# Splitting the last MLP down-projection and its final norm into two 256-column halves, and sharing the previous group's final norm across engines

A Trainium2 kernel in raw Bass for eight cores, reviewed for correctness before it was run.

## The reference

~~~python
import jax, jax.numpy as jnp
from jax import lax
import numpy as np
D_MODEL = 1024
BATCH = 8
SEQ = 2048
DEPTH = 1
MLA_HEADS = 8
MLA_NOPE = 64
MLA_ROPE = 32
MLA_V = 64
Q_LORA = 384
KV_LORA = 256
ROPE_THETA = 10000.0
SWA_HEADS = 8
SWA_KV_HEADS = 2
SWA_HEAD_DIM = 64
WINDOW = 128
Q_BLOCK = 128
D_FF = 4 * D_MODEL
EPS = 1e-6
MIX_WIDTH = MLA_HEADS * MLA_V + SWA_HEADS * SWA_HEAD_DIM
SWA_Q_COLS = SWA_HEADS * SWA_HEAD_DIM
SWA_KV_COLS = SWA_KV_HEADS * SWA_HEAD_DIM
IN_COLS = Q_LORA + KV_LORA + MLA_ROPE + SWA_Q_COLS + 2 * SWA_KV_COLS
N_MOD = 6
kernel_name = "hybrid_mla_swa_sink_alibi_sqrelu_adaln"
def rmsnorm(x, g):
    xf = x.astype(jnp.float32)
    y = xf * lax.rsqrt(jnp.mean(xf * xf, axis=-1, keepdims=True) + EPS)
    return (y * g.astype(jnp.float32)).astype(x.dtype)
def rope(x, pos):
    r = x.shape[-1]
    freqs = ROPE_THETA ** (-jnp.arange(0, r, 2, dtype=jnp.float32) / r)
    ang = pos[:, None] * freqs[None, :]
    cos = jnp.cos(ang)[None, :, None, :]
    sin = jnp.sin(ang)[None, :, None, :]
    xf = x.astype(jnp.float32)
    x1, x2 = xf[..., : r // 2], xf[..., r // 2:]
    out = jnp.concatenate([x1 * cos - x2 * sin, x1 * sin + x2 * cos], axis=-1)
    return out.astype(x.dtype)
def alibi_slopes(n):
    return jnp.asarray([2.0 ** (-8.0 * (h + 1) / n) for h in range(n)], dtype=jnp.float32)
def mla_group(q_lat, kv_lat, k_rope, g_qa, w_qb, g_kva, w_kvb):
    b, s, _ = q_lat.shape
    q = jnp.einsum('bsr,rhd->bshd', rmsnorm(q_lat, g_qa), w_qb)
    kv = jnp.einsum('bsr,rhd->bshd', rmsnorm(kv_lat, g_kva), w_kvb)
    pos = jnp.arange(s, dtype=jnp.float32)
    q_nope = q[..., :MLA_NOPE]
    q_pe = rope(q[..., MLA_NOPE:], pos)
    k_nope = kv[..., :MLA_NOPE]
    v = kv[..., MLA_NOPE:]
    k_pe = rope(k_rope[:, :, None, :], pos)[:, :, 0, :]
    scale = (MLA_NOPE + MLA_ROPE) ** -0.5
    nb = s // Q_BLOCK
    qn_b = q_nope.reshape(b, nb, Q_BLOCK, MLA_HEADS, MLA_NOPE).transpose(1, 0, 2, 3, 4)
    qp_b = q_pe.reshape(b, nb, Q_BLOCK, MLA_HEADS, MLA_ROPE).transpose(1, 0, 2, 3, 4)
    kpos = jnp.arange(s)
    def block(args):
        i, qn, qp = args
        sc = (jnp.einsum('bqhd,bkhd->bhqk', qn, k_nope).astype(jnp.float32)
              + jnp.einsum('bqhd,bkd->bhqk', qp, k_pe).astype(jnp.float32)) * scale
        qpos = i * Q_BLOCK + jnp.arange(Q_BLOCK)
        causal = kpos[None, :] <= qpos[:, None]
        sc = jnp.where(causal[None, None], sc, -jnp.inf)
        p = jax.nn.softmax(sc, axis=-1).astype(v.dtype)
        return jnp.einsum('bhqk,bkhd->bqhd', p, v)
    out = lax.map(block, (jnp.arange(nb), qn_b, qp_b))
    return out.transpose(1, 0, 2, 3, 4).reshape(b, s, MLA_HEADS * MLA_V)
def swa_group(q, k, v, sinks):
    b, s, _ = q.shape
    nb = s // Q_BLOCK
    grp = SWA_HEADS // SWA_KV_HEADS
    qb = q.reshape(b, nb, Q_BLOCK, SWA_KV_HEADS, grp, SWA_HEAD_DIM)
    kb = k.reshape(b, nb, Q_BLOCK, SWA_KV_HEADS, SWA_HEAD_DIM)
    vb = v.reshape(b, nb, Q_BLOCK, SWA_KV_HEADS, SWA_HEAD_DIM)
    zpad = jnp.zeros_like(kb[:, :1])
    kw = jnp.concatenate([jnp.concatenate([zpad, kb[:, :-1]], axis=1), kb], axis=2)
    vw = jnp.concatenate([jnp.concatenate([zpad, vb[:, :-1]], axis=1), vb], axis=2)
    sc = jnp.einsum('bnqkgd,bnjkd->bnkgqj', qb, kw).astype(jnp.float32) * (SWA_HEAD_DIM ** -0.5)
    qi = jnp.arange(Q_BLOCK)[:, None] + Q_BLOCK
    kj = jnp.arange(2 * Q_BLOCK)[None, :]
    dist = qi - kj
    blk = jnp.arange(nb)
    valid = ((dist >= 0) & (dist < WINDOW))[None] & ((blk[:, None, None] > 0) | (kj[None] >= Q_BLOCK))
    slopes = alibi_slopes(SWA_HEADS).reshape(SWA_KV_HEADS, grp)
    sc = sc - slopes[:, :, None, None] * dist.astype(jnp.float32)[None, None]
    sc = jnp.where(valid[None, :, None, None], sc, -jnp.inf)
    sink = jnp.broadcast_to(sinks.astype(jnp.float32).reshape(1, 1, SWA_KV_HEADS, grp, 1, 1),
                            sc.shape[:-1] + (1,))
    p = jax.nn.softmax(jnp.concatenate([sc, sink], axis=-1), axis=-1)[..., :-1]
    out = jnp.einsum('bnkgqj,bnjkd->bnqkgd', p.astype(v.dtype), vw)
    return out.reshape(b, s, SWA_Q_COLS)
def setup_inputs(seed: int = 0) -> dict:
    key = jax.random.key(seed)
    ks = jax.random.split(key, 20)
    n = jax.random.normal
    f32 = jnp.float32
    return {
        "x": n(ks[0], (BATCH, SEQ, D_MODEL), f32),
        "c": n(ks[1], (BATCH, D_MODEL), f32),
        "w_ada": n(ks[2], (DEPTH, D_MODEL, N_MOD * D_MODEL), f32) * D_MODEL ** -0.5,
        "b_ada": n(ks[3], (DEPTH, N_MOD * D_MODEL), f32) * 0.02,
        "norm_mix_g": 1.0 + 0.05 * n(ks[4], (DEPTH, D_MODEL), f32),
        "w_in": n(ks[5], (DEPTH, D_MODEL, IN_COLS), f32) * D_MODEL ** -0.5,
        "g_qa": 1.0 + 0.05 * n(ks[6], (DEPTH, Q_LORA), f32),
        "w_qb": n(ks[7], (DEPTH, Q_LORA, MLA_HEADS, MLA_NOPE + MLA_ROPE), f32) * Q_LORA ** -0.5,
        "g_kva": 1.0 + 0.05 * n(ks[8], (DEPTH, KV_LORA), f32),
        "w_kvb": n(ks[9], (DEPTH, KV_LORA, MLA_HEADS, MLA_NOPE + MLA_V), f32) * KV_LORA ** -0.5,
        "sinks": 0.5 * n(ks[10], (DEPTH, SWA_HEADS), f32),
        "w_o": n(ks[11], (DEPTH, MIX_WIDTH, D_MODEL), f32) * MIX_WIDTH ** -0.5,
        "norm_mlp_g": 1.0 + 0.05 * n(ks[12], (DEPTH, D_MODEL), f32),
        "w_up": n(ks[13], (DEPTH, D_MODEL, D_FF), f32) * D_MODEL ** -0.5,
        "w_down": n(ks[14], (DEPTH, D_FF, D_MODEL), f32) * D_FF ** -0.5,
        "final_g": 1.0 + 0.05 * n(ks[15], (D_MODEL,), f32),
    }
def reference(x, c, w_ada, b_ada, norm_mix_g, w_in, g_qa, w_qb, g_kva, w_kvb, sinks,
              w_o, norm_mlp_g, w_up, w_down, final_g):
    o1 = Q_LORA
    o2 = o1 + KV_LORA
    o3 = o2 + MLA_ROPE
    o4 = o3 + SWA_Q_COLS
    o5 = o4 + SWA_KV_COLS
    silu_c = jax.nn.silu(c)
    for l in range(DEPTH):
        mod = jnp.einsum('bd,de->be', silu_c, w_ada[l]) + b_ada[l]
        sh1, sc1, g1, sh2, sc2, g2 = jnp.split(mod[:, None, :], N_MOD, axis=-1)
        h = rmsnorm(x, norm_mix_g[l]) * (1.0 + sc1) + sh1
        proj = jnp.einsum('bsd,de->bse', h, w_in[l])
        y_mla = mla_group(proj[..., :o1], proj[..., o1:o2], proj[..., o2:o3],
                          g_qa[l], w_qb[l], g_kva[l], w_kvb[l])
        y_swa = swa_group(proj[..., o3:o4], proj[..., o4:o5], proj[..., o5:], sinks[l])
        mix = jnp.concatenate([y_mla, y_swa], axis=-1)
        x = x + g1 * jnp.einsum('bse,ed->bsd', mix, w_o[l])
        h = rmsnorm(x, norm_mlp_g[l]) * (1.0 + sc2) + sh2
        u = jnp.square(jax.nn.relu(jnp.einsum('bsd,df->bsf', h, w_up[l])))
        x = x + g2 * jnp.einsum('bsf,fd->bsd', u, w_down[l])
    return rmsnorm(x, final_g)
~~~

## The kernel before

This version passed the check below.

Parts that the change does not touch are left out, as marked.

~~~python
import numpy as np
import concourse.bass as bass
import concourse.mybir as mybir
from concourse.bass_utils import run_bass_kernel_spmd
from contextlib import ExitStack
F32 = mybir.dt.float32
BF16 = mybir.dt.bfloat16
ALU = mybir.AluOpType
AF = mybir.ActivationFunctionType
T = 2048
D = 1024
NT = 16
KC = 8
NG = 4
EPS = 1e-6
NEG = -1.0e6
PH_ALL = "sa012x3yce"
def _sz(dt):
    return 2 if dt == BF16 else 4
class Alloc:
    def __init__(self, name, lo, hi, phases):
        self.name, self.lo, self.hi, self.phases = name, lo, hi, phases
        self.bufs = []
        self.overl = []
class Buf:
    __slots__ = ("name", "alloc", "w", "r", "dsem", "dcnt")
    def __init__(self, name, alloc=None):
        self.name, self.alloc = name, alloc
        self.w = None
# ... lines 30 to 44 left out
class Sched:
    ENGS = ["pe", "act", "dve", "pool", "sp"]
# ... lines 47 to 74 left out
    def op(self, eng, fn, r=(), w=()):
# ... lines 76 to 78 left out
        return o
    def dma(self, q, fn, key, r=(), w=()):
        o = Op(q, fn)
        o.dma = True
# ... lines 83 to 88 left out
    def emit(self, nc, es, block, handles):
        sem_budget = [0]
        def newsem(name):
            sem_budget[0] += 1
            return es.enter_context(nc.semaphore(name))
# ... lines 94 to 159 left out
class Arena:
    def __init__(self, nbytes, plan):
        self.nbytes, self.plan = nbytes, plan
        self.allocs = []
        self.t = None
    def alloc(self, name, nbytes, phases):
        nbytes = (nbytes + 63) // 64 * 64
        lo = self.plan[name] if self.plan is not None else 0
# ... lines 168 to 223 left out
SBUF_BYTES = 207 * 1024
def build_program(plan=None):
    nc = bass.Bass("TRN2", target_bir_lowering=False)
    S = Sched()
    AR = Arena(SBUF_BYTES, plan)
    def din(name, shape, dt=F32):
        return nc.dram_tensor(name, list(shape), dt, kind="ExternalInput").ap()
# ... lines 231 to 244 left out
    out_d = nc.dram_tensor("out", [NG * 128, KC * 512], F32, kind="ExternalOutput").ap()
    es = ExitStack()
    with es:
        AR.t = es.enter_context(nc.sbuf_tensor("arena", [128, AR.nbytes // 2], BF16))
        PS = es.enter_context(nc.psum_tensor("ps", [128, 8, 512], F32))
        bankb = [Buf(f"bank{i}") for i in range(8)]
        def bk(i, rows=None, cols=None):
            r0, r1 = rows if rows else (0, 128)
            c0, c1 = cols if cols else (0, 512)
# ... lines 254 to 269 left out
        CCOL, BADA, GQKV, SINK = COLS[:, 0:8], COLS[:, 8:56], COLS[:, 80:85], COLS[:, 88:96]
        GCOLS = COLS[:, 56:80].rearrange("p (a b) -> p a b", a=3, b=8)
# ... lines 272 to 359 left out
        NQ = 10
# ... lines 361 to 382 left out
        NSQ = 6
# ... lines 384 to 399 left out
        TK = [LATF[:, i, :] for i in range(2)]
# ... lines 401 to 421 left out
        PSTR = AR.nbytes // 2
# ... lines 423 to 433 left out
        def bcast_row(d_ap, n):
            return bass.AP(tensor=d_ap.tensor, offset=d_ap.offset, ap=[[0, 128], [1, n]])
        def mm(bank, rows, cols, lhsT, rhs, start, stop, r):
            S.op("pe", lambda h: h.matmul(bk(bank, rows, cols), lhsT=lhsT, rhs=rhs, start=start, stop=stop),
                 r=r, w=[bankb[bank]])
# ... lines 439 to 484 left out
        class Rot:
            def __init__(self, banks):
                self.banks, self.i = banks, 0
            def next(self):
                b = self.banks[self.i % len(self.banks)]
                self.i += 1
# ... lines 491 to 569 left out
        def a_streams(G, rot):
# ... lines 571 to 610 left out
            def kv_norm():
                for m in range(2):
                    S.op("dve", lambda h, m=m: h.scalar_tensor_tensor(out=KVN[:, m, :], in0=LATF[:, m, :], scalar=GQKV[:, 3 + m:4 + m],
                                                                      in1=RR[0], op0=ALU.mult, op1=ALU.mult),
                         r=[bLF[m], bRR[0], bCOLS], w=[bKN[m]])
            def q_norm():
                S.op("dve", lambda h: h.tensor_tensor(out=CSX, in0=CSX, in1=RR[1], op=ALU.mult),
                     r=[bCSX, bRR[1]], w=[bCSX])
            def rope_after(b):
                for i in range(2):
                    r0 = 64 + 32 * i
                    S.op("dve", lambda h, i=i, r0=r0: h.scalar_tensor_tensor(
                        out=TK[i][64:96, :], in0=bk(b, (r0, r0 + 32)), scalar=BCOL[r0:r0 + 32, 10:11], in1=CSX[r0:r0 + 32, :],
                        op0=ALU.add, op1=ALU.mult), r=[bankb[b], bCSX, bBCOL], w=[bTK[i]])
            def rope_add():
                for i in range(2):
                    r0 = 64 + 32 * i
                    S.op("dve", lambda h, r0=r0: h.tensor_tensor(out=KPE[r0:r0 + 32, :], in0=TK[0][64:96, :],
                                                                in1=TK[1][64:96, :], op=ALU.add),
                         r=bTK, w=[bKPE])
            def rope_copy(h0):
# ... lines 632 to 634 left out
            def k_after(hp):
                def f(b):
                    for half in range(2):
                        hh = 2 * hp + half
                        copy_on("dve" if half and G > 0 else "act", K_[G][0:64, hh, :], bk(b, (half * 64, half * 64 + 64)),
                                [bankb[b]], [bK[G][hh][0]])
                return f
            def v_after(t):
                def f(b):
                    copy_on("dve", v_tile_out(t), bk(b).rearrange("p (a b c) -> p a b c", a=4, b=2, c=64),
                            [bankb[b]], [bV[G][t % 4]])
                return f
            def q_after(hh):
                qs = (G * 8 + hh) % NQ
                def f(b):
                    S.op("dve", lambda h: h.tensor_tensor(out=QG[qs], in0=bk(b), in1=CSX, op=ALU.mult),
                         r=[bankb[b], bCSX], w=[bQG[qs]])
                return f
            def v_ones():
                S.op("pool", lambda h: h.memset(rap(V_E0[G] + 64, [[192, 16], [1, 64]]), 1.0), w=[bVones[G]])
            HT, bHT = HTG[min(G, 1)], bHTG[min(G, 1)]
            lats = [it(proj(rot, m, lat_after(m), G)) for m in range(5)]
# ... lines 657 to 668 left out
        def run_items(items):
            for _, f, _ in items:
                f()
        S.dma("sp", lambda h: h.dma_start(out=COLS, in_=cols_d), bCOLS, w=[bCOLS])
        S.op("dve", lambda h: h.memset(EPSC, EPS), w=[bEPS])
        S.op("dve", lambda h: h.memset(ONESB, 1.0), w=[bONES])
        S.op("act", lambda h: h.activation(out=SILU, in_=CCOL, func=AF.Silu), r=[bCOLS], w=[bSILU])
        S.op("act", lambda h: h.activation(out=SK8, in_=SINK, func=AF.Exp), r=[bCOLS], w=[bSK8])
        for hh in range(8):
            kv, g = hh // 4, hh % 4
            S.op("dve", lambda h, hh=hh, kv=kv, g=g: h.tensor_scalar(
                out=ESK[kv * 64:kv * 64 + 64, g * 128:(g + 1) * 128], in0=ONESB[kv * 64:kv * 64 + 64, :],
                scalar1=SK8[kv * 64:kv * 64 + 64, hh:hh + 1], scalar2=None, op0=ALU.mult),
                 r=[bSK8, bONES], w=[bESK])
        x_dma(0)
        csx_load(0)
        first = [4, 5, 6, 7, 0, 1, 2, 3]
        def win_dma(blk):
            S.dma("pool", lambda h: h.dma_start(out=WIN[blk].rearrange("p a b -> p (a b)"),
                                                in_=win_d[blk * 128:(blk + 1) * 128, :]), bWIN[blk], w=[bWIN[blk]])
        for i in range(4):
            ada_dma(first[i], (i + 2) % 8)
        for blk in (0, 1, 2, 3, 4):
            win_dma(blk)
        S.dma("pool", lambda h: h.dma_start(out=WINR.rearrange("p a b -> p (a b)"), in_=winr_d), bWINR, w=[bWINR])
        for i in range(4, 8):
            ada_dma(first[i], (i + 2) % 8)
        win_dma(5)
        S.dma("pool", lambda h: h.dma_start(out=WKV.rearrange("p a b -> p (a b)"), in_=wkv_d), bWKV, w=[bWKV])
        S.dma("pool", lambda h: h.dma_start(out=WQB.rearrange("p a b -> p (a b)"), in_=wqb_d), bWQB, w=[bWQB])
        S.dma("pool", lambda h: h.dma_start(out=IDENTB, in_=identf_d), bIDENT, w=[bIDENT])
        S.dma("pool", lambda h: h.dma_start(out=TRI, in_=tri_d), bTRI, w=[bTRI])
        for blk in (6, 7, 8, 9, 10):
            win_dma(blk)
        S.dma("pool", lambda h: h.dma_start(out=SMASK.rearrange("p a b c -> p (a b c)"), in_=smask_d), bSM, w=[bSM])
        S.op("pool", lambda h: h.memset(rap(SWV_E0 + 64, [[192, 16], [1, 64]]), 1.0), w=[bSWVones])
        rot0 = Rot([2, 3, 4, 5, 6, 7])
        for k in range(8):
            x_square(k)
        for i in range(4):
            for f in ada_items(first[i], (i + 2) % 8, i % 2):
                f()
            if i == 1:
                for k in range(8):
                    x_sum(k, 2)
        S.op("dve", lambda h: h.scalar_tensor_tensor(out=GC1, in0=MODCOL[:, 8:16], scalar=1.0, in1=GCOLS[:, 0, :],
                                                     op0=ALU.add, op1=ALU.mult),
             r=bMOD[4:8] + [bCOLS], w=[bGC1])
        for k in range(8):
            x_scale(k, 0)
# ... lines 719 to 725 left out
        for i in range(4, 8):
            for f in ada_items(first[i], (i + 2) % 8, i % 2):
                f()
        sh = MODCOL[:, 0:8]
        S.op("dve", lambda h: h.tensor_copy(out=SHC[:, :, 0], in_=sh), r=bMOD[0:4], w=[bSHC])
        S.op("dve", lambda h: h.tensor_tensor(out=SHL, in0=sh, in1=SHC[:, :, 0], op=ALU.subtract), r=bMOD[0:4] + [bSHC], w=[bSHL])
        S.op("dve", lambda h: h.tensor_copy(out=SHC[:, :, 1], in_=SHL), r=[bSHL], w=[bSHC])
        def bias_cols(blks, bank):
            for m in blks:
                for k in range(8):
                    if m == 10:
                        mm(bank, (64, 128), (20, 22), WINR[:, k, :], SHC[:, k, :], k == 0, k == 7, [bWINR, bSHC])
                    else:
                        mm(bank, None, (2 * m, 2 * m + 2), WIN[m][:, k, :], SHC[:, k, :], k == 0, k == 7, [bWIN[m], bSHC])
            m0, n = blks[0], len(blks)
            p0 = 64 if m0 == 10 else 0
            S.op("dve", lambda h: h.tensor_copy(out=BTMP[p0:128, m0:m0 + n, :], in_=bk(bank, (p0, 128), (2 * m0, 2 * m0 + 2 * n)).rearrange(
                "p (a b) -> p a b", a=n, b=2)), r=[bankb[bank]], w=[bBTMP])
            S.op("dve", lambda h: h.tensor_tensor(out=BCOL[p0:128, m0:m0 + n], in0=BTMP[p0:128, m0:m0 + n, 0],
                                                  in1=BTMP[p0:128, m0:m0 + n, 1], op=ALU.add), r=[bBTMP], w=[bBCOL])
        bias_cols([0, 1, 2, 3, 4], 0)
        bias_cols([10], 1)
        S.op("dve", lambda h: h.tensor_tensor(out=BCOL[:, 12:15], in0=BCOL[:, 2:5], in1=GQKV[:, 0:3], op=ALU.mult),
             r=[bBCOL, bCOLS], w=[bBCOL])
        for f in held[:5]:
            f()
# ... lines 752 to 757 left out
        for k in range(8):
            for i, col in enumerate((MODCOL, SHL)):
                S.op("pool", lambda h, k=k, i=i, col=col: h.tensor_scalar(
                    out=SHB[:, i, k, :], in0=ONESB, scalar1=col[:, k:k + 1], scalar2=None, op0=ALU.mult),
                     r=bMOD[0:4] + [bSHL, bONES], w=[bSHB])
        swk_, swq_, swv_ = swa_streams(0, rot0)
        for part in rope[:2] + [swk_]:
# ... lines 765 to 769 left out
        def bias_v(bank):
            for k in range(8):
                for i in range(2):
                    mm(bank, None, (0, 128), SHB[:, i, k, :], WIN[10][:, k, :], k == 0 and i == 0, k == 7 and i == 1,
                       [bSHB, bWIN[10]])
            S.op("dve", lambda h: h.tensor_copy(out=BIASV, in_=bk(bank, None, (0, 128))), r=[bankb[bank]], w=[bBIASV])
        ada_dma(8, 0)
        ada_dma(9, 1)
        MLA_SCALE = float(96 ** -0.5)
        SWA_SCALE = 0.125
        SPAIRS = [(0, 1), (2, 3)]
        OBANKS = [4, 5]
        LAG = 2
        ctr = {"sp": 0, "pt": 0, "ob": 0, "nl": 0}
        class Unit:
            first = False
            last = False
        def mla_units(G, hh):
            units = []
# ... lines 789 to 809 left out
            for u in units:
                u.kind, u.G, u.h, u.ob = "mla", G, hh, ob
            units[0].first = True
            units[-1].last = True
            return units
        def emit_scores(u):
            u.pair = SPAIRS[ctr["sp"] % 2]
            ctr["sp"] += 1
            if u.kind == "mla":
                qs = (u.G * 8 + u.h) % NQ
                opened = set()
                for (idx, j, c0, c1, q0) in u.sc:
                    b = u.pair[idx]
                    last = not u.msk and idx not in opened
                    S.op("pe", lambda h, j=j, c0=c0, c1=c1, q0=q0, b=b, st=(idx not in opened), last=last: h.matmul(
                        bk(b, None, (c0, c1)), lhsT=K_[j // 4][:, u.h, (j % 4) * 128:(j % 4 + 1) * 128],
                        rhs=QG[qs][:, q0:q0 + c1 - c0], start=st, stop=last, skip_group_check=True),
                         r=bK[j // 4][u.h] + [bQG[qs]], w=[bankb[b]])
                    opened.add(idx)
                for (idx, c0, c1) in u.msk:
                    b = u.pair[idx]
                    S.op("pe", lambda h, b=b, c0=c0, c1=c1: h.matmul(bk(b, None, (c0, c1)), lhsT=IDENTB, rhs=TRI[:, 0:c1 - c0],
                                                                     start=False, stop=True, skip_group_check=True),
                         r=[bIDENT, bTRI], w=[bankb[b]])
            else:
                n, kv = u.n, u.kv
                r0, r1 = kv * 64, kv * 64 + 64
                qv = SWQ[r0:r1, n % 4, :, :].rearrange("p a b -> p (a b)")
                for idx in ((0, 1) if n > 0 else (1,)):
                    tkt = n - 1 + idx
                    b = u.pair[idx]
                    mm(b, None, None, SWK[r0:r1, tkt * 128:(tkt + 1) * 128], qv, True, False, [bSWK[tkt // 4]] + bSWQ)
                    mm(b, None, None, IDENTB, SMASK[:, idx, kv, :], False, True, [bIDENT, bSM])
        def emit_exp(u):
            u.pt = p = ctr["pt"] % 3
            ctr["pt"] += 1
            if u.kind == "mla":
                i0, i1, c0, c1 = u.exp
                sc = MLA_SCALE
            else:
                i0, i1, c0, c1 = (0 if u.n > 0 else 1), 2, 0, 512
                sc = SWA_SCALE
            b0 = u.pair[0]
            if i1 - i0 == 2:
                S.op("act", lambda h: h.activation(out=PT[p][:, :, c0:c1], in_=PS[:, b0:b0 + 2, c0:c1], func=AF.Exp, scale=sc),
                     r=[bankb[b0], bankb[b0 + 1]], w=[bPT[p]])
            else:
                S.op("act", lambda h: h.activation(out=PT[p][:, i0, c0:c1], in_=bk(b0 + i0, None, (c0, c1)), func=AF.Exp, scale=sc),
                     r=[bankb[b0 + i0]], w=[bPT[p]])
        def norm_pair(nl, out_ap, in_num, in_ld, w):
            S.op("act", lambda h: h.activation(out=LD[nl], in_=LD[nl], func=AF.Exp, scale=-1.0), r=bLD[nl], w=bLD[nl])
            S.op("pool", lambda h: h.tensor_tensor(out=out_ap, in0=in_num, in1=in_ld, op=ALU.mult),
                 r=bNUM[nl] + bLD[nl], w=w)
        def emit_pv(u):
            p, ob = u.pt, u.ob
            if u.kind == "mla":
                for i, (j, idx, c0, c1, q0) in enumerate(u.pv):
                    S.op("pe", lambda h, j=j, idx=idx, c0=c0, c1=c1, q0=q0, st=u.first and i == 0,
                         sp_=u.last and i == len(u.pv) - 1: h.matmul(
                             bk(ob, None, (q0, q0 + c1 - c0)), lhsT=vaug(j, u.h), rhs=PT[p][:, idx, c0:c1], start=st, stop=sp_,
                             skip_group_check=True),
                         r=[bV[j // 4][j % 4], bVones[j // 4], bPT[p]], w=[bankb[ob]])
                if not u.last:
                    return
                odd = u.h % 2
# ... lines 875 to 878 left out
                u_dn = (0, 64) if odd else (64, 128)
                S.op("dve", lambda h: h.tensor_copy(out=NUM[nl][u_lo[0]:u_lo[1], :], in_=bk(ob, u_lo)),
                     r=[bankb[ob]], w=[bNUM[nl][odd]])
                def later():
                    S.op("act", lambda h: h.activation(out=LD[nl][u_lo[0]:u_lo[1], :], in_=bk(ob, u_dn), func=AF.Ln),
                         r=[bankb[ob]], w=[bLD[nl][odd]])
                    if odd:
                        hp = u.h // 2
                        norm_pair(nl, MIXT[u.G][:, hp, :], NUM[nl], LD[nl], [bMIXT[u.G][hp]])
                deferred.append(later)
            else:
                n, kv = u.n, u.kv
                idxs = (0, 1) if n > 0 else (1,)
                for ii, idx in enumerate(idxs):
                    tkt = n - 1 + idx
                    mm(ob, None, None, swvaug(tkt, kv), PT[p][:, idx, :], ii == 0, ii == len(idxs) - 1,
                       [bSWV[tkt], bSWVones, bPT[p]])
                if kv == 0:
# ... lines 897 to 899 left out
                dn = (0, 64) if kv else (64, 128)
                S.op("dve", lambda h: h.tensor_tensor(out=LD[nl][o[0]:o[1], :], in0=bk(ob, dn), in1=ESK[o[0]:o[1], :], op=ALU.add),
                     r=[bankb[ob], bESK], w=[bLD[nl][kv]])
                S.op("dve", lambda h: h.tensor_copy(out=NUM[nl][o[0]:o[1], :], in_=bk(ob, o)),
                     r=[bankb[ob]], w=[bNUM[nl][kv]])
                def later():
                    S.op("act", lambda h: h.activation(out=LD[nl], in_=LD[nl], func=AF.Ln), r=bLD[nl], w=bLD[nl])
                    q4 = lambda v: v.rearrange("p (g q) -> p g q", g=4, q=128)
                    norm_pair(nl, MIXT[u.G][:, 4:8, (n % 4) * 128:(n % 4 + 1) * 128], q4(NUM[nl]), q4(LD[nl]),
# ... lines 909 to 911 left out
        def load_up(q):
            s_ = q % 2
            for i in range(2):
                S.dma("pool", lambda h, i=i: h.dma_start(
                    out=WUP[s_][:, 4 * i:4 * i + 4, :].rearrange("p a b -> p (a b)"),
                    in_=wup_d[q * 128:(q + 1) * 128, i * 4096:(i + 1) * 4096]), bWUP[s_], w=[bWUP[s_]] if i == 0 else [])
        def load_down(q):
            s_ = q % 2
            for i in range(2):
                S.dma("pool", lambda h, i=i: h.dma_start(
                    out=WDN[s_][:, 4 * i:4 * i + 4, :].rearrange("p a b -> p (a b)"),
                    in_=wdn_d[q * 128:(q + 1) * 128, i * 4096:(i + 1) * 4096]), bWDN[s_], w=[bWDN[s_]] if i == 0 else [])
        def load_pass(q):
            load_up(q)
# ... lines 926 to 934 left out
        def pop():
            c, f, tag = filler.pop(0)
            f()
            if tag:
                done.add(tag)
            return c
        def fill(c):
            budget[0] += c
            while filler and budget[0] >= filler[0][0]:
                budget[0] -= pop()
        def need(tag):
            while tag not in done:
                pop()
                budget[0] = 0.0
        def push_unit(u, c):
# ... lines 950 to 953 left out
            pending.append(u)
            if len(pending) > LAG:
                emit_pv(pending.pop(0))
            fill(c / 2)
# ... lines 958 to 960 left out
        def x1_dma(G):
            S.dma("sp", lambda h: h.dma_start(out=X1T[G].rearrange("p a b -> p (a b)"), in_=xt_d[G * 128:(G + 1) * 128, :]),
                  bX1D[G], w=[bX1D[G]] + bX1[G])
        def flat(ls):
            return [x for l in ls for x in l]
        def spread(pe, side):
            out, n, m, d = [], len(pe), len(side), 0
            for i, x in enumerate(pe):
                out.append(x)
                while d < m and (d + 1) * n <= (i + 1) * m:
                    out.append(side[d])
                    d += 1
            return out + side[d:]
        scale_items = [(3.5, lambda k=k: x_scale(k), None) for k in range(8)]
        done |= {("qp", 0, 0), ("qp", 0, 1)} | {("qp", g, h_) for g in range(1, NG) for h_ in range(8)}
        sq2 = {}
        sq2_ctr = [0]
        def square_of(G, k, eng="act", tree=False):
            s = sq2_ctr[0] % NSQ2
            sq2_ctr[0] += 1
            sq2[(G, k)] = s
            if eng == "act":
                S.op("act", lambda h: h.activation(out=SQ2[s], in_=X1T[G][:, k, :], func=AF.Square), r=[bX1[G][k]], w=[bSQ2[s]])
            else:
                S.op("pool", lambda h: h.tensor_tensor(out=SQ2[s], in0=X1T[G][:, k, :], in1=X1T[G][:, k, :], op=ALU.mult),
                     r=[bX1[G][k]], w=[bSQ2[s]])
            if tree:
                s0 = sq2[(G, max(k - 1, 0))]
                pool_sum(ACC2, bACC2, [SQ2[s0], SQ2[s]], [bSQ2[s0], bSQ2[s]], k, 8)
        def wo_items(G, rot, eng):
            mix = [([bMIXT[G][c]] if c < 4 else bMIXT[G][4]) for c in range(8)]
            items = []
            for fb in range(8):
                def after(b, fb=fb):
                    S.op("dve", lambda h: h.scalar_tensor_tensor(
                        out=X1T[G][:, fb, :], in0=bk(b), scalar=MODCOL[:, 16 + fb:17 + fb], in1=X1T[G][:, fb, :],
                        op0=ALU.mult, op1=ALU.add), r=[bankb[b], bMOD[8 + fb // 2], bX1D[G], bX1[G][fb]], w=[bX1[G][fb]])
                    square_of(G, fb, eng, tree=True)
                items += it(group(rot, None, None, [(WO[:, c, fb * 128:(fb + 1) * 128], MIXT[G][:, c, :], mix[c] + [bWO])
                                                    for c in range(8)], after))
            return items
        def c_wo(G, between=()):
            for i, (_, f, _) in enumerate(wo_items(G, rotC, "act")):
                if i % 8 == 0 and 3 <= i // 8 < 3 + len(between):
                    between[i // 8 - 3]()
                f()
        def adas(a, b):
            return [ada_stream(n2, rotB) for n2 in range(a, b)]
        for G in range(NG):
            swap = [(0.0, lambda G=G: csx_load(G + 1), None)]
            xnext = [(0.0, lambda G=G: x_dma(G + 2), None)] if G + 2 < NG else []
            scales = [[x] for x in scale_items]
            if G == 0:
                bq = [(5.0, lambda: bias_cols([6, 7, 8, 9], rotB.next()), None)]
                bv = [(5.0, lambda: bias_v(rotB.next()), None)]
                sq = [[x] for x in square_items]
                groups = [qp[2], qp[3]] + spread([bq, swq_[0]], sq[:4]) + spread([swq_[1], swq_[2]], sq[4:])
                groups += [x_sum_stream(rotB)] + spread([swq_[3], bv] + swv_ + qp[4:], scales) + [swap, xnext]
            else:
                k_, q_, v_ = swa_streams(G, rotB)
                groups = [swap] + [k_] + q_ + v_
                if G + 1 < NG:
                    groups += spread([[]] * 3, scales) + [xnext]
            if G + 1 < NG:
                lats, kvstat, kr, rope, qstat, kp, vp, qp = a_streams(G + 1, rotB)
                body = lats + [kvstat, kr, qstat] + rope
# ... lines 1027 to 1035 left out
            else:
                filler += flat(groups[1:])
                S.dma("pool", lambda h: h.dma_start(out=WO.rearrange("p a b -> p (a b)"), in_=wo_d), bWO, w=[bWO])
                x1_dma(0)
                filler.append((0.0, lambda: x1_dma(1), None))
                filler += wo_items(0, rotB, "pool")
            order = []
            for hp in range(4):
                for hh in (2 * hp, 2 * hp + 1):
                    order += mla_units(G, hh)
                ns = [hp] if 0 < G < NG - 1 else [[], [0], [1], [2, 3]][hp]
                for n_ in ns:
                    for kv in range(2):
# ... lines 1049 to 1052 left out
                        order.append(u)
            left = len(order)
            for u in order:
                need(("swa", u.n) if u.kind == "swa" else ("qp", G, u.h))
# ... lines 1057 to 1060 left out
        while pending:
            emit_pv(pending.pop(0))
            run_deferred()
        S.op("dve", lambda h: h.scalar_tensor_tensor(out=GC2, in0=MODCOL[:, 32:40], scalar=1.0, in1=GCOLS[:, 1, :],
                                                     op0=ALU.add, op1=ALU.mult), r=bMOD[16:20] + [bCOLS], w=[bGC2])
        for g in range(2, NG):
            x1_dma(g)
        load_pass(0)
        rotC = Rot([0, 1, 2, 3])
        rotS = Rot([4, 5])
        def sums(G, tree=False):
            b = rotS.next()
            for k in ((7,) if tree else range(8)):
                s = sq2[(G, k)]
                mm(b, None, None, ONESB, SQ2[s], tree or k == 0, k == 7, [bONES, bSQ2[s]])
            rstd_rows(b, RX2, bRX2, D)
        tmp_ctr = [0]
        def in_parts(first, one, n):
            def turn(i):
                if i == 0:
                    first()
                else:
                    for k in range((i - 1) * 8 // n, i * 8 // n):
                        one(k)
            return [lambda i=i: turn(i) for i in range(n + 1)]
        def c_norm(G):
            def one(k):
                t_ = tmp_ctr[0] % 3
                tmp_ctr[0] += 1
                S.op("dve", lambda h: h.scalar_tensor_tensor(
                    out=TMP[t_], in0=X1T[G][:, k, :], scalar=GC2[:, k:k + 1], in1=RX2, op0=ALU.mult, op1=ALU.mult),
                     r=[bX1[G][k], bGC2, bRX2], w=[bTMP[t_]])
                S.op("act", lambda h: h.activation(out=H2T[G][:, k, :], in_=TMP[t_], func=AF.Identity,
                                                   bias=MODCOL[:, 24 + k:25 + k]),
                     r=[bTMP[t_], bMOD[12 + k // 2]], w=[bH2[G][k]])
            return in_parts(lambda: sums(G, True), one, 4)
        rotU = Rot([0, 1, 2, 3])
        rotD = Rot([4, 5, 6, 7])
        rt_ctr = [0]
        def mlp_up(q, G):
            s_, us = q % 2, (q * 4 + G) % 2
            for fc in range(8):
                b = rotU.next()
                for k in range(8):
                    mm(b, None, None, WUP[s_][:, k, fc * 128:(fc + 1) * 128], H2T[G][:, k, :], k == 0, k == 7,
                       [bWUP[s_], bH2[G][k]])
                rs = rt_ctr[0] % 3
                rt_ctr[0] += 1
                S.op("act", lambda h, b=b, rs=rs: h.activation(out=TMP[rs], in_=bk(b), func=AF.Relu), r=[bankb[b]], w=[bTMP[rs]])
                S.op("act", lambda h, rs=rs, fc=fc: h.activation(out=UT[us][:, fc, :], in_=TMP[rs], func=AF.Square),
                     r=[bTMP[rs]], w=[bUT[us][fc]])
        def mlp_down(q, G, between=()):
            s_, us = q % 2, (q * 4 + G) % 2
            for fb in range(8):
                if 3 <= fb < 3 + len(between):
                    between[fb - 3]()
                b = rotD.next()
                for fc in range(8):
                    mm(b, None, None, WDN[s_][:, fc, fb * 128:(fb + 1) * 128], UT[us][:, fc, :], fc == 0, fc == 7,
                       [bWDN[s_], bUT[us][fc]])
                S.op("dve", lambda h, b=b, fb=fb: h.scalar_tensor_tensor(
                    out=X1T[G][:, fb, :], in0=bk(b), scalar=MODCOL[:, 40 + fb:41 + fb], in1=X1T[G][:, fb, :],
                    op0=ALU.mult, op1=ALU.add), r=[bankb[b], bMOD[20 + fb // 2], bX1[G][fb]], w=[bX1[G][fb]])
                if q == 3:
                    square_of(G, fb, tree=G < NG - 1)
                    if G == NG - 1 and fb % 3 == 2:
                        S.op("act", lambda h, fb=fb: h.activation(out=X1T[G][:, fb, :], in_=X1T[G][:, fb, :], func=AF.Copy,
                                                                  scale=GCOLS[:, 2, fb:fb + 1]),
                             r=[bX1[G][fb], bCOLS], w=[bX1[G][fb]])
        def final(G):
            last = G == NG - 1
            def one(k):
                if last and k % 3 == 2:
                    S.op("pool", lambda h: h.tensor_tensor(out=X1T[G][:, k, :], in0=X1T[G][:, k, :], in1=RX2, op=ALU.mult),
                         r=[bX1[G][k], bRX2], w=[bX1[G][k]])
                else:
                    S.op("dve", lambda h: h.scalar_tensor_tensor(
                        out=X1T[G][:, k, :], in0=X1T[G][:, k, :], scalar=GCOLS[:, 2, k:k + 1], in1=RX2, op0=ALU.mult, op1=ALU.mult),
                         r=[bX1[G][k], bCOLS, bRX2], w=[bX1[G][k]])
                k0 = k if last else k - 1
                if last or k % 2:
                    od = S.dma("sp", lambda h: h.dma_start(
                        out=out_d[G * 128:(G + 1) * 128, k0 * 512:(k + 1) * 512],
                        in_=X1T[G][:, k0:k + 1, :].rearrange("p a b -> p (a b)")), bX1[G][k], r=bX1[G][k0:k + 1])
                    S.final.append(od)
            return in_parts(lambda: sums(G, not last), one, 4)
        for G in range(1, NG):
            c_wo(G, c_norm(G - 1))
        load_pass(1)
        mlp_up(0, 0)
        for f in c_norm(NG - 1):
            f()
        seq = [(q, G) for q in range(4) for G in range(NG)]
        for i, (q, G) in enumerate(seq):
            if i + 1 < len(seq):
                mlp_up(*seq[i + 1])
            mlp_down(q, G, final(G - 1) if q == 3 and G > 0 else ())
            if G == NG - 1 and q + 2 < 4:
                load_pass(q + 2)
        for f in final(NG - 1):
            f()
        block = es.enter_context(nc.Block())
        S.emit(nc, es, block, None)
    return nc
def _host_consts():
    identf = np.eye(128, dtype=np.float32)
    i = np.arange(32)
    freqs = 10000.0 ** (-(i % 16).astype(np.float64) / 16.0)
    ang = freqs[:, None] * np.arange(T, dtype=np.float64)[None, :]
    sgn = np.where(i < 16, -1.0, 1.0)[:, None]
    csx = np.concatenate([np.ones((64, T)), np.cos(ang), np.sin(ang) * sgn], axis=0).astype(np.float32)
    tk = np.arange(128)[:, None]
    tq = np.arange(128)[None, :]
    tri = np.where(tk <= tq, 0.0, NEG)
    tri = np.concatenate([tri, tri], axis=1).astype(np.float32)
    smask = np.zeros((128, 2, 2, 4, 128), dtype=np.float32)
    for kv in range(2):
        for g in range(4):
            h = kv * 4 + g
            slope = 2.0 ** (-(h + 1))
            d_own = (tq - tk).astype(np.float64)
            d_prev = (128 + tq - tk).astype(np.float64)
            smask[:, 1, kv, g, :] = np.where(tk <= tq, -slope * d_own * 8.0, NEG)
            smask[:, 0, kv, g, :] = np.where(tk > tq, -slope * d_prev * 8.0, NEG)
    return identf, csx, tri, smask.reshape(128, 2048)
def _tiles(w, nblk, bc):
    c = w.shape[0] // 128
    return np.ascontiguousarray(w.reshape(c, 128, nblk, bc).transpose(2, 1, 0, 3).reshape(nblk * 128, c * bc))
_NC_CACHE = {}
def kernel(x, c, w_ada, b_ada, norm_mix_g, w_in, g_qa, w_qb, g_kva, w_kvb, sinks,
           w_o, norm_mlp_g, w_up, w_down, final_g):
    f = lambda a: np.ascontiguousarray(np.asarray(a, dtype=np.float32))
    x, c = f(x), f(c)
    w_in0 = f(w_in)[0]
    o3 = 672
    swq = w_in0[:, o3:o3 + 512].reshape(D, 2, 4, 64).transpose(0, 2, 1, 3).reshape(D, 512)
    kr = w_in0[:, 640:672]
    win_l = np.concatenate([w_in0[:, 384:640], w_in0[:, 0:384], w_in0[:, o3 + 512:o3 + 640], swq, w_in0[:, o3 + 640:1440]], axis=1)
    winr_l = np.concatenate([kr, kr[:, 16:32], kr[:, 0:16]], axis=1)
    wqb0 = f(w_qb)[0]
    wqb_l = np.concatenate([wqb0[:, :, 0:96], wqb0[:, :, 80:96], wqb0[:, :, 64:80]], axis=2).reshape(384, 1024)
    wkvb0 = f(w_kvb)[0]
    wkv_l = np.concatenate([wkvb0[:, :, 0:64].reshape(256, 512), wkvb0[:, :, 64:128].reshape(256, 512)], axis=1)
    wo0 = f(w_o)[0]
    wo_swa = wo0[512:].reshape(2, 4, 64, D).transpose(1, 0, 2, 3).reshape(512, D)
    wo_l = np.concatenate([wo0[:512], wo_swa], axis=0)
    wdn_l = f(w_down)[0].reshape(4, 8, 128, 1024).transpose(0, 2, 1, 3).reshape(512, 8192)
    identf, csx, tri, smask = _host_consts()
    col = lambda a: f(a).reshape(-1, 128).T
    shared = {
        "wada": _tiles(f(w_ada)[0], 24, 256), "win": _tiles(win_l, 11, 128),
        "winr": _tiles(winr_l, 1, 64), "wqb": _tiles(wqb_l, 1, 1024), "wkv": _tiles(wkv_l, 1, 1024),
# ... lines 1213 to 1216 left out
    for b in range(8):
        m = dict(shared)
        m["xt"] = np.ascontiguousarray(x[b].reshape(NG, 512, KC, 128).transpose(0, 3, 2, 1).reshape(NG * 128, KC * 512))
        cols = np.zeros((128, 96), dtype=np.float32)
        cols[:, 0:8] = c[b].reshape(8, 128).T
# ... lines 1222 to 1226 left out
        in_maps.append(m)
    if "nc" not in _NC_CACHE:
        _NC_CACHE["nc"] = build_program(place(build_program(), SBUF_BYTES))
    nc = _NC_CACHE["nc"]
    res = run_bass_kernel_spmd(nc, in_maps, core_ids=list(range(8)))
    outs = []
    for b in range(8):
        o = np.asarray(res.results[b]["out"], dtype=np.float32).reshape(NG, 128, KC, 512)
        outs.append(o.transpose(0, 3, 2, 1).reshape(T, D))
    return np.stack(outs, axis=0)
~~~

## The change

The tail of the kernel is shortened. The last down-projection (q = 3, G = 3) runs as two halves of 256 tokens, so that the final RMS norm and the output DMAs of the first half overlap the matmuls of the second. Per-half buffers (`bXH`, `bSQH`, `bRXH`) track the halves separately. The preceding group's final norm is divided between DVE and an ACT plus Pool pair, so that DVE stays free for the last residual adds.

~~~diff
--- before.py
+++ after.py
@@ -1121,30 +1121,82 @@
                 S.op("dve", lambda h, b=b, fb=fb: h.scalar_tensor_tensor(
                     out=X1T[G][:, fb, :], in0=bk(b), scalar=MODCOL[:, 40 + fb:41 + fb], in1=X1T[G][:, fb, :],
                     op0=ALU.mult, op1=ALU.add), r=[bankb[b], bMOD[20 + fb // 2], bX1[G][fb]], w=[bX1[G][fb]])
                 if q == 3:
-                    square_of(G, fb, tree=G < NG - 1)
-                    if G == NG - 1 and fb % 3 == 2:
-                        S.op("act", lambda h, fb=fb: h.activation(out=X1T[G][:, fb, :], in_=X1T[G][:, fb, :], func=AF.Copy,
-                                                                  scale=GCOLS[:, 2, fb:fb + 1]),
-                             r=[bX1[G][fb], bCOLS], w=[bX1[G][fb]])
+                    square_of(G, fb, tree=True)
         def final(G):
-            last = G == NG - 1
+            shared = G == NG - 2
             def one(k):
-                if last and k % 3 == 2:
+                if shared and k % 2:
+                    S.op("act", lambda h: h.activation(out=X1T[G][:, k, :], in_=X1T[G][:, k, :], func=AF.Copy,
+                                                       scale=GCOLS[:, 2, k:k + 1]), r=[bX1[G][k], bCOLS], w=[bX1[G][k]])
                     S.op("pool", lambda h: h.tensor_tensor(out=X1T[G][:, k, :], in0=X1T[G][:, k, :], in1=RX2, op=ALU.mult),
                          r=[bX1[G][k], bRX2], w=[bX1[G][k]])
                 else:
                     S.op("dve", lambda h: h.scalar_tensor_tensor(
                         out=X1T[G][:, k, :], in0=X1T[G][:, k, :], scalar=GCOLS[:, 2, k:k + 1], in1=RX2, op0=ALU.mult, op1=ALU.mult),
                          r=[bX1[G][k], bCOLS, bRX2], w=[bX1[G][k]])
-                k0 = k if last else k - 1
-                if last or k % 2:
+                if k % 2:
                     od = S.dma("sp", lambda h: h.dma_start(
-                        out=out_d[G * 128:(G + 1) * 128, k0 * 512:(k + 1) * 512],
-                        in_=X1T[G][:, k0:k + 1, :].rearrange("p a b -> p (a b)")), bX1[G][k], r=bX1[G][k0:k + 1])
+                        out=out_d[G * 128:(G + 1) * 128, (k - 1) * 512:(k + 1) * 512],
+                        in_=X1T[G][:, k - 1:k + 1, :].rearrange("p a b -> p (a b)")), bX1[G][k], r=bX1[G][k - 1:k + 1])
                     S.final.append(od)
-            return in_parts(lambda: sums(G, not last), one, 4)
+            return in_parts(lambda: sums(G, True), one, 4)
+        bXH = [[Buf(f"XH{k}_{i}", bX1[NG - 1][0].alloc) for i in range(2)] for k in range(8)]
+        bRXH = [Buf(f"RXH{i}", bRX2.alloc) for i in range(2)]
+        def last_down(q, G, between):
+            s_, us = q % 2, (q * 4 + G) % 2
+            sq0 = sq2_ctr[0]
+            sq2_ctr[0] += 8
+            slots = [(sq0 + k) % NSQ2 for k in range(8)]
+            rs = [4, 5]
+            bSQH = [[Buf(f"SQH{k}_{i}", bSQ2[slots[k]].alloc) for i in range(2)] for k in range(8)]
+            def norm(i):
+                c0, c1 = i * 256, i * 256 + 256
+                def total():
+                    b = rotS.next()
+                    for k in range(8):
+                        mm(b, None, (c0, c1), ONESB, SQ2[slots[k]][:, c0:c1], k == 0, k == 7, [bONES, bSQH[k][i]])
+                    S.op("act", lambda h: h.activation(out=RX2[:, c0:c1], in_=bk(b, None, (c0, c1)), func=AF.Ln, scale=1.0 / D, bias=EPSC),
+                         r=[bankb[b], bEPS, bRX2], w=[bRXH[i]])
+                    S.op("act", lambda h: h.activation(out=RX2[:, c0:c1], in_=RX2[:, c0:c1], func=AF.Exp, scale=-0.5),
+                         r=[bRXH[i]], w=[bRXH[i]])
+                def one(k):
+                    if k % 3 == 2:
+                        S.op("pool", lambda h: h.tensor_tensor(out=X1T[G][:, k, c0:c1], in0=X1T[G][:, k, c0:c1], in1=RX2[:, c0:c1],
+                                                               op=ALU.mult), r=[bXH[k][i], bRXH[i]], w=[bXH[k][i]])
+                    else:
+                        S.op("dve", lambda h: h.scalar_tensor_tensor(
+                            out=X1T[G][:, k, c0:c1], in0=X1T[G][:, k, c0:c1], scalar=GCOLS[:, 2, k:k + 1], in1=RX2[:, c0:c1],
+                            op0=ALU.mult, op1=ALU.mult), r=[bXH[k][i], bCOLS, bRXH[i]], w=[bXH[k][i]])
+                    if k % 2:
+                        od = S.dma("sp", lambda h: h.dma_start(
+                            out=out_d[G * 128:(G + 1) * 128, :].rearrange("p (k t) -> p k t", k=8)[:, k - 1:k + 1, c0:c1],
+                            in_=X1T[G][:, k - 1:k + 1, c0:c1]), bXH[k][i], r=[bXH[k - 1][i], bXH[k][i]])
+                        S.final.append(od)
+                return in_parts(total, one, 4)
+            for i in range(2):
+                c0, c1 = i * 256, i * 256 + 256
+                for fb in range(8):
+                    if 1 <= fb < 1 + len(between):
+                        between[fb - 1]()
+                    b = rotD.next()
+                    for fc in range(8):
+                        mm(b, None, (c0, c1), WDN[s_][:, fc, fb * 128:(fb + 1) * 128], UT[us][:, fc, c0:c1], fc == 0, fc == 7,
+                           [bWDN[s_], bUT[us][fc]])
+                    S.op("dve", lambda h, b=b, fb=fb: h.scalar_tensor_tensor(
+                        out=X1T[G][:, fb, c0:c1], in0=bk(b, None, (c0, c1)), scalar=MODCOL[:, 40 + fb:41 + fb],
+                        in1=X1T[G][:, fb, c0:c1], op0=ALU.mult, op1=ALU.add),
+                         r=[bankb[b], bMOD[20 + fb // 2], bX1[G][fb]], w=[bXH[fb][i]])
+                    S.op("act", lambda h, fb=fb: h.activation(out=SQ2[slots[fb]][:, c0:c1], in_=X1T[G][:, fb, c0:c1], func=AF.Square),
+                         r=[bXH[fb][i], bSQ2[slots[fb]]], w=[bSQH[fb][i]])
+                    if fb % 3 == 2:
+                        S.op("act", lambda h, fb=fb: h.activation(out=X1T[G][:, fb, c0:c1], in_=X1T[G][:, fb, c0:c1], func=AF.Copy,
+                                                                  scale=GCOLS[:, 2, fb:fb + 1]),
+                             r=[bXH[fb][i], bCOLS], w=[bXH[fb][i]])
+                between = norm(i)
+            for f in between:
+                f()
         for G in range(1, NG):
             c_wo(G, c_norm(G - 1))
         load_pass(1)
         mlp_up(0, 0)
@@ -1153,13 +1205,14 @@
         seq = [(q, G) for q in range(4) for G in range(NG)]
         for i, (q, G) in enumerate(seq):
             if i + 1 < len(seq):
                 mlp_up(*seq[i + 1])
+            if i + 1 == len(seq):
+                last_down(q, G, final(G - 1))
+                break
             mlp_down(q, G, final(G - 1) if q == 3 and G > 0 else ())
             if G == NG - 1 and q + 2 < 4:
                 load_pass(q + 2)
-        for f in final(NG - 1):
-            f()
         block = es.enter_context(nc.Block())
         S.emit(nc, es, block, None)
     return nc
 def _host_consts():
~~~

## The check

The check is the build for the chip, then a run in the instruction-level simulator with its race detector on. The run must end, and the outputs must be finite and agree with the reference within bounds. The ways it can end:

A. it passes
B. a data race: two accesses to the same memory (SBUF, PSUM or DRAM) that nothing orders, a PSUM bank conflict among them
C. a semaphore race: a wait that different increments can meet, or an increment or clear that is not ordered with a wait and can change what the wait sees
D. deadlock or hang: instructions wait on each other for ever, whether the build finds the cycle, the simulator stops, or the run times out
E. NaN or inf turns up in an output or on the way
F. wrong values: finite, but they differ from the reference by more than the check allows
G. a read of memory that was never written or still holds another tile's data, or an access out of bounds
H. the build refuses the kernel: no space, an operand or instruction that the hardware rules do not allow, or a check of the builder such as low-precision accumulation
I. the chip stops the program with an error

## The review, before the run

**Tracking.** `Buf` keeps one writer `w` and a list of readers `r`. Listing a buffer in `r=` should therefore wait only for its last writer. Only `w=` waits for its readers.

**RX2 (least trust).** `final(2)` now has Pool read all 512 columns for odd k: `in1=RX2, op=ALU.mult), r=[bX1[G][k], bRX2]`. Its last part is emitted at fb = 5 of half 0. At fb = 1 of half 1, `total()` has ACT write `RX2[:, 0:256]` with `r=[bankb[b], bEPS, bRX2], w=[bRXH[i]]`.
- The last writer of `bRX2` should be ACT itself (the hidden `rstd_rows`, which `total` mirrors). `bRXH[i]` is a fresh buffer with no history. Neither waits for the Pool readers.
- A transitive path was sought. After the k = 7 Pool multiply, only the SP output DMA waits on Pool. ACT squares wait on DVE. PE waits on ACT and on bank readers. DVE's even k do not touch Pool.
- DVE's own RX2 reads are ordered: DVE residual add → ACT square → PE sums → ACT Ln. The Pool reads are not, so this is an unordered read/write pair. In the old code nothing wrote RX2 after Pool read it.

**SQ2.** The squares use the same form: `r=[bXH[fb][i], bSQ2[slots[fb]]], w=[bSQH[fb][i]]`. The old version summed eight separate squares, so NSQ2 is at least 8.
- If NSQ2 is exactly 8, the fb = 0 square overwrites group 2's slot 0. Pool's tree sum read that slot, and ACT has no wait on it.
- From fb = 1 on, `sums(2)` (Pool → PE → ACT) closes the order.

**Late binding.** `S.op` stores the lambda and `S.emit` runs it at the end, which is why older loops bind `c0=c0, c1=c1`. In `last_down` the loop does `c0, c1 = i * 256, i * 256 + 256`, yet its DVE and ACT lambdas bind only `b` and `fb`. At emit time both halves see 256 and 512.
- The `mm` calls take their slices at once, so half 0's matmuls fill bank columns 0:256.
- Half 0's residual add reads stale bank columns 256:512 and adds them to `X1T[3][:, fb, 256:512]`.
- Columns 0:256 never get the last MLP quarter. Their norm sums read old SQ2 contents.
- For fb = 2 and 5 the gain lands twice on the upper half and never on the lower.
- `norm(i)` has its own frame per call, so its `c0`, `c1` are right.
- The results are finite, since those banks were filled earlier, but token rows 1536–2047 come out wrong. This alone would fail the comparison.
- From fb = 1 of half 1 on, the misplaced accesses appear ordered: `total(0)` makes PE wait for all half-0 squares, and DVE follows PE.

**Checked and found safe.**
- PSUM: `rotS` banks 4 and 5 overlap `rotD`, but every use goes through `bankb`. Each start/stop group finishes before the next one in that bank.
- Output DMA: keyed on `bXH[k][i]`, it reads `bXH[k - 1][i]` and `bXH[k][i]`, its DRAM ranges are disjoint, and `S.final` holds all of them.
- Semaphores: eight `bXH` keys replace the eight former `bX1[3]` keys, so the number does not grow.
- Deadlock: dependencies point backward in emission order on in-order engines.
- Loop end: the `break` skips `mlp_down`, which `last_down` replaces, and a `load_pass` that would not run at q = 3.
- Space: no new SBUF is allocated. The 256-column operands and the strided DRAM output are legal.

Two faults stand. The unordered RX2 access should be reported while the simulator runs. The wrong columns show only when outputs are compared afterwards. The main doubt is whether the hidden dependency code also makes `r=` wait for earlier readers. If it does, wrong values come first.

Chances: A 2%, B 57%, C 1%, D 1%, E 1%, F 35%, G 2%, H 1%, I 0%.

Forecast: B

## The result

The version failed with a data race.

~~~text
RaceCondition: Single-core race (core 0)
WRITE(arena) without proper synchronization with prior op READ(arena) which is Pool instruction #182, but this WRITE is only synchronized with Pool instructions through #178.
Prior Instruction I-8642 :  PL TensorTensor out=[dt.float32@arena_set+12208:[[52992, 128], [1, 512]]] in=[dt.float32@arena_set+12208:[[52992, 128], [1, 512]], dt.float32@arena_set+46512:[[52992, 128], [1, 512]]] op=AluOpType.mult  update:S[s_pool]++1
Current Instruction I-6898 : ACT Activation out=[dt.float32@arena_set+46512:[[52992, 128], [1, 256]]] in=[dt.float32@ps_set+2560:[[4096, 128], [1, 256]], dt.float32@arena_set+320:[[52992, 128], [1, 1]], 0.0009765625, 0] func=ActivationFunctionType.Ln  update:S[s_act]++1
~~~

## The repair

A later version passed the same check. Against the failing version:

~~~diff
--- before.py
+++ after.py
@@ -1151,56 +1151,58 @@
             rs = [4, 5]
             bSQH = [[Buf(f"SQH{k}_{i}", bSQ2[slots[k]].alloc) for i in range(2)] for k in range(8)]
             def norm(i):
                 c0, c1 = i * 256, i * 256 + 256
                 def total():
                     b = rotS.next()
                     for k in range(8):
                         mm(b, None, (c0, c1), ONESB, SQ2[slots[k]][:, c0:c1], k == 0, k == 7, [bONES, bSQH[k][i]])
                     S.op("act", lambda h: h.activation(out=RX2[:, c0:c1], in_=bk(b, None, (c0, c1)), func=AF.Ln, scale=1.0 / D, bias=EPSC),
-                         r=[bankb[b], bEPS, bRX2], w=[bRXH[i]])
+                         r=[bankb[b], bEPS], w=[bRXH[i]] + ([] if i else [bRX2]))
                     S.op("act", lambda h: h.activation(out=RX2[:, c0:c1], in_=RX2[:, c0:c1], func=AF.Exp, scale=-0.5),
                          r=[bRXH[i]], w=[bRXH[i]])
                 def one(k):
                     if k % 3 == 2:
                         S.op("pool", lambda h: h.tensor_tensor(out=X1T[G][:, k, c0:c1], in0=X1T[G][:, k, c0:c1], in1=RX2[:, c0:c1],
                                                                op=ALU.mult), r=[bXH[k][i], bRXH[i]], w=[bXH[k][i]])
                     else:
                         S.op("dve", lambda h: h.scalar_tensor_tensor(
                             out=X1T[G][:, k, c0:c1], in0=X1T[G][:, k, c0:c1], scalar=GCOLS[:, 2, k:k + 1], in1=RX2[:, c0:c1],
                             op0=ALU.mult, op1=ALU.mult), r=[bXH[k][i], bCOLS, bRXH[i]], w=[bXH[k][i]])
                     if k % 2:
                         od = S.dma("sp", lambda h: h.dma_start(
                             out=out_d[G * 128:(G + 1) * 128, :].rearrange("p (k t) -> p k t", k=8)[:, k - 1:k + 1, c0:c1],
                             in_=X1T[G][:, k - 1:k + 1, c0:c1]), bXH[k][i], r=[bXH[k - 1][i], bXH[k][i]])
                         S.final.append(od)
                 return in_parts(total, one, 4)
-            for i in range(2):
+            def half(i, between):
                 c0, c1 = i * 256, i * 256 + 256
                 for fb in range(8):
                     if 1 <= fb < 1 + len(between):
                         between[fb - 1]()
                     b = rotD.next()
                     for fc in range(8):
                         mm(b, None, (c0, c1), WDN[s_][:, fc, fb * 128:(fb + 1) * 128], UT[us][:, fc, c0:c1], fc == 0, fc == 7,
                            [bWDN[s_], bUT[us][fc]])
                     S.op("dve", lambda h, b=b, fb=fb: h.scalar_tensor_tensor(
                         out=X1T[G][:, fb, c0:c1], in0=bk(b, None, (c0, c1)), scalar=MODCOL[:, 40 + fb:41 + fb],
                         in1=X1T[G][:, fb, c0:c1], op0=ALU.mult, op1=ALU.add),
-                         r=[bankb[b], bMOD[20 + fb // 2], bX1[G][fb]], w=[bXH[fb][i]])
+                         r=[bankb[b], bMOD[20 + fb // 2], bX1[G][fb]], w=[bXH[fb][i]] + ([] if i else [bX1[G][fb]]))
                     S.op("act", lambda h, fb=fb: h.activation(out=SQ2[slots[fb]][:, c0:c1], in_=X1T[G][:, fb, c0:c1], func=AF.Square),
-                         r=[bXH[fb][i], bSQ2[slots[fb]]], w=[bSQH[fb][i]])
+                         r=[bXH[fb][i]], w=[bSQH[fb][i]] + ([] if i else [bSQ2[slots[fb]]]))
                     if fb % 3 == 2:
                         S.op("act", lambda h, fb=fb: h.activation(out=X1T[G][:, fb, c0:c1], in_=X1T[G][:, fb, c0:c1], func=AF.Copy,
                                                                   scale=GCOLS[:, 2, fb:fb + 1]),
                              r=[bXH[fb][i], bCOLS], w=[bXH[fb][i]])
-                between = norm(i)
-            for f in between:
+            half(0, between)
+            between = norm(0)
+            half(1, between)
+            for f in norm(1):
                 f()
         for G in range(1, NG):
             c_wo(G, c_norm(G - 1))
         load_pass(1)
         mlp_up(0, 0)
         for f in c_norm(NG - 1):
             f()
         seq = [(q, G) for q in range(4) for G in range(NG)]
         for i, (q, G) in enumerate(seq):
~~~

## Which parts matter

Each of these was run through the same check:

- only the part of the repair at lines 1160 to 1160 (from `r=[bankb[b], bEPS, bRX2], w=[bRXH[i]])`) of the failing version: gave wrong values ("output 0 (8, 2048, 1024): relative error 5.248e-01 (under 2e-2 is asked for); farthest at (6, 1900, 528): 9.466835975646973 for -6.474727630615234")
- only the part of the repair at lines 1177 to 1177 (from `for i in range(2):`) of the failing version: gave wrong values ("output 0 (8, 2048, 1024): relative error 5.000e-01 (under 2e-2 is asked for); farthest at (2, 2002, 728): 0.0 for 10.308751106262207")
- only the part of the repair at lines 1189 to 1191 (from `r=[bankb[b], bMOD[20 + fb // 2], bX1[G][fb]], w=[bXH[fb][i]])`) of the failing version: failed with a data race, as before
- the repair without its part at lines 1160 to 1160 (from `r=[bankb[b], bEPS, bRX2], w=[bRXH[i]])`) of the failing version: failed with a data race, as before
- the repair without its part at lines 1189 to 1191 (from `r=[bankb[b], bMOD[20 + fb // 2], bX1[G][fb]], w=[bXH[fb][i]])`) of the failing version: passed the check
- the repair without its part at lines 1196 to 1197 (from `between = norm(i)`) of the failing version: gave wrong values ("output 0 (8, 2048, 1024): relative error 5.000e-01 (under 2e-2 is asked for); farthest at (2, 2002, 728): 0.0 for 10.308751106262207")

## Why

Two independent faults sit in the change. The race is the one that stops the run.

**The race.** `final` now has `shared = G == NG - 2`, so for group 2 and odd `k` Pool executes `in1=RX2, op=ALU.mult), r=[bX1[G][k], bRX2]`. In `last_down` the five parts of `final(2)` run at `fb` 1 to 5 of half 0. They are the sums, then `k` 0–1, 2–3, 4–5 and 6–7. The last of these Pool reads of RX2, for `k = 7`, is therefore emitted at `fb = 5` of half 0.

At `fb = 1` of half 1, `between[0]` is `total()` of `norm(0)`. Its ACT `Ln` writes `RX2[:, c0:c1]` with `r=[bankb[b], bEPS, bRX2], w=[bRXH[i]]`. Naming `bRX2` as a read does not order the write after earlier readers. `bRXH[0]` is new and has no readers of its own.

The message fits. The `Ln` writes 256 columns at float32 offset 46512, from `ps_set+2560`, which is bank 5 (2560 / 512) from column 0, so it is the first half. The prior operation is a Pool multiply that reads all 512 columns at 46512. Pool is ordered only through #178. `last_down` adds no Pool work before that point except the four multiplies for `k` = 1, 3, 5 and 7. These would be #179 to #182, with #182 the `k = 7` one. #178 would then be the last Pool sum, which the PE sums of `final(2)` waited for. This count assumes the hidden `pool_sum` emits nothing later.

In the old code only `final(3)` read RX2 on Pool, and nothing wrote RX2 after it.

**What removes it.** The repair's `w=[bRXH[i]] + ([] if i else [bRX2])` makes half 0's `Ln` a write of `bRX2`, so it waits for every reader. Half 1's `Ln` follows on the same in-order ACT queue, so it does not need the wait again. The runs decide this. The line alone ends the race report, and the repair without it races as before. It adds a real wait, so it is a cure.

**The second fault.** With that line alone the run gives wrong values. The loop's DVE and ACT lambdas bind no more than `b` and `fb` and take `c0` and `c1` from `last_down`'s frame. Lambdas run at `S.emit`, so both halves use 256 and 512, while `mm` took its slices at the call. Half 0's matmuls fill columns 0:256, which no residual add reads. Half 0's add takes stale bank columns into tokens 256–511 of the group. The worst token, 1900, is 364 within group 3, in that upper half. `def half(i, between)` gives each half its own frame. With the calls `half(0, between)`, `norm(0)`, `half(1, between)` and the `Ln` line, the check passes.

The def and its calls work only together. In the two runs that keep the def and drop the calls, `half` is never called, group 3's output is never written, and zeroing a quarter of the tokens gives the 5.000e-01 seen. Those two runs therefore say nothing about the race.

**No part in the failure.** The added `bX1[G][fb]` and `bSQ2[slots[fb]]` writes at lines 1189 to 1191 are not needed. The repair passes without them, and alone they leave the race.

**Not settled.** The evidence does not show the hidden dependency code, the value of `NSQ2`, or how the 5.248e-01 divides between the two halves.

## On a chip

It could do harm on a chip: engines run independently and are ordered only by semaphores (the Trainium skill, "Trainium Architecture — The Big Picture"), so a late Pool would multiply group 2's first 256 columns by the logarithm or by group 3's scale. By the code, roughly four blocks of matmuls lie between the read and the write, so most runs might come out right; no chip run is shown. The wrong half slices would do harm on every run, since they are in the emitted instructions.

## The review in hindsight

The review was right in letter and in cause. The step that decided it was asking what orders the write in `total()` against the new Pool readers, and then seeking a transitive path: "only the SP output DMA waits on Pool". It placed the last read at `fb = 5` of half 0 and the write at `fb = 1` of half 1, which fits the pair the tool names; that #182 is the `k = 7` multiply rests on the count above.

It also found the late binding and ranked it after the race. The run with only the `Ln` line repaired confirms that order, because it ends in wrong values.

Its doubt about SQ2 was conditional on `NSQ2` being 8. The repair passes without the added `bSQ2` write, so no race shows there. The lines that would settle why are left out. Its assumption that `r=` waits only for the last writer was also a guess about hidden code, stated as such, and the runs bear it out.

## What to carry to other kernels

When a change gives a shared buffer a reader on another engine, find the next write to that buffer and check that it is declared as a write of the buffer the readers named. Finer tracking objects for parts of an old buffer start with no history, and naming the old one as a read does not wait for its readers. When instructions are recorded as lambdas and emitted later, every loop variable in an operand slice must be bound or live in its own function frame. A race report can hide such a wrong-value fault behind it, so keep reading after the first find.
